# A change to a kernel

A Trainium2 kernel in Tile. Each change is traced through the code before it is run; then its result is given, and at the end why.

## The inputs

From the reference program:

~~~python
D_MODEL = 1024
BATCH = 1
SEQ = 1024
DEPTH = 2
N_MIXERS = 2
Q_BLOCK = 128
EPS = 1e-6
POS_OFFSET_MAX = 4096
MLA_HEADS = 16
MLA_NOPE = 64
MLA_ROPE = 32
MLA_V = 64
MLA_Q_RANK = 384
MLA_KV_RANK = 256
ROPE_BASE = 10000.0
MLA_GATE = MLA_HEADS * MLA_V
MLA_IN = MLA_Q_RANK + MLA_KV_RANK + MLA_ROPE + MLA_GATE
DIFF_HD = 64
DIFF_HEADS = D_MODEL // (2 * DIFF_HD)
DIFF_W = DIFF_HEADS * 2 * DIFF_HD
DIFF_IN = 4 * DIFF_W
N_MLA = (DEPTH + 1) // 2
N_DIFF = DEPTH // 2
kernel_name = "hybrid_mla_diffattn_adaln_encoder"
_drawn_inputs = setup_inputs
def setup_inputs(seed: int = 0) -> dict:
    key = jax.random.key(seed)
    ks = jax.random.split(key, 24)
    f32 = jnp.float32
    D = D_MODEL
    def nrm(k, shape, fan_in):
        return jax.random.normal(k, shape, f32) * (fan_in ** -0.5)
    def gain(k, shape):
        return 1.0 + 0.02 * jax.random.normal(k, shape, f32)
    x = jax.random.normal(ks[0], (BATCH, SEQ, D), f32)
    c = jax.random.normal(ks[1], (BATCH, D), f32)
    offs = jax.random.randint(ks[2], (BATCH, 1), 0, POS_OFFSET_MAX, dtype=jnp.int32)
    positions = (offs + jnp.arange(SEQ, dtype=jnp.int32)[None, :]).astype(jnp.int32)
    return {
        "x": x,
        "c": c,
        "positions": positions,
        "ada_w": nrm(ks[3], (DEPTH, D, 3 * D), D),
        "ada_b": 0.02 * jax.random.normal(ks[4], (DEPTH, 3 * D), f32),
        "norm_g": gain(ks[5], (DEPTH, D)),
        "mla_w_in": nrm(ks[6], (N_MLA, D, MLA_IN), D),
        "mla_q_norm_g": gain(ks[7], (N_MLA, MLA_Q_RANK)),
        "mla_w_q_up": nrm(ks[8], (N_MLA, MLA_Q_RANK, MLA_HEADS * (MLA_NOPE + MLA_ROPE)), MLA_Q_RANK),
        "mla_kv_norm_g": gain(ks[9], (N_MLA, MLA_KV_RANK)),
        "mla_w_kv_up": nrm(ks[10], (N_MLA, MLA_KV_RANK, MLA_HEADS * (MLA_NOPE + MLA_V)), MLA_KV_RANK),
        "mla_w_o": nrm(ks[11], (N_MLA, MLA_GATE, D), MLA_GATE),
        "diff_w_in": nrm(ks[12], (N_DIFF, D, DIFF_IN), D),
        "diff_lq1": 0.1 * jax.random.normal(ks[13], (N_DIFF, DIFF_HD), f32),
        "diff_lk1": 0.1 * jax.random.normal(ks[14], (N_DIFF, DIFF_HD), f32),
        "diff_lq2": 0.1 * jax.random.normal(ks[15], (N_DIFF, DIFF_HD), f32),
        "diff_lk2": 0.1 * jax.random.normal(ks[16], (N_DIFF, DIFF_HD), f32),
        "diff_head_g": gain(ks[17], (N_DIFF, 2 * DIFF_HD)),
        "diff_w_o": nrm(ks[18], (N_DIFF, DIFF_W, D), DIFF_W),
        "final_g": gain(ks[19], (D,)),
    }
def setup_inputs(seed=0):
    import zlib
    import numpy as np
    out = dict(_drawn_inputs(seed))
    spreads = {}
    factors = {'ada_b': 2.768,
     'norm_g': 5.533,
     'mla_q_norm_g': 8.0,
     'mla_kv_norm_g': 8.0,
     'diff_lq1': 3.784,
     'diff_lk1': 5.814,
     'diff_lq2': 3.726,
     'diff_lk2': 5.218,
     'diff_head_g': 8.0,
     'final_g': 2.822}
    for name, (base, spread) in spreads.items():
        noise = np.random.default_rng([zlib.crc32(name.encode()), seed]).standard_normal(out[name].shape)
        drawn = base * np.exp(spread * noise) if base else spread * noise
        out[name] = __import__('jax').numpy.asarray(drawn.astype(out[name].dtype))
    for name, factor in factors.items():
        out[name] = (out[name] * factor).astype(out[name].dtype)
    return out
~~~

## The kernel

This version passes the check below. Parts that the changes do not touch are left out, as marked.

~~~python
import math
from contextlib import ExitStack
import concourse.bass as bass
import concourse.tile as tile
from concourse import mybir
from concourse.masks import make_identity
F32 = mybir.dt.float32
F32R = mybir.dt.float32r
I32 = mybir.dt.int32
AF = mybir.ActivationFunctionType
ALU = mybir.AluOpType
AX = mybir.AxisListType
PSUM = bass.MemoryType.PSUM
DRAM = bass.MemoryType.DRAM
P = 128
# ... lines 16 to 46 left out
def body(tc, x, c, positions, ada_w, ada_b, norm_g, mla_w_in, mla_q_norm_g, mla_w_q_up,
         mla_kv_norm_g, mla_w_kv_up, mla_w_o, diff_w_in, diff_lq1, diff_lk1, diff_lq2,
# ... lines 49 to 51 left out
    with ctx:
# ... lines 53 to 55 left out
        psp = ctx.enter_context(tc.tile_pool(name="ps", bufs=2, space=PSUM))
# ... lines 57 to 64 left out
        def S_():
            return psp.tile([P, 2, 512], F32, tag="S", name=nm("S"))
        def T_():
            return psp.tile([P, 512], F32, tag="T", name=nm("T"))
        def A_():
            return psp.tile([P, 512], F32, tag="A", name=nm("A"))
# ... lines 71 to 74 left out
        V, A, G, T = nc.vector, nc.scalar, nc.gpsimd, nc.tensor
        f = lambda ap: ap.bitcast(F32)
        def hi(eng, o, i):
            if eng == "A":
                A.activation(o, i, AF.Copy)
            elif eng == "V":
                V.tensor_copy(o, i)
            else:
                G.tensor_scalar(o, i, 1.0, 1.0, op0=ALU.mult, op1=ALU.mult)
        def lo(eng, o, i, h):
            (V if eng == "V" else G).tensor_tensor(o, i, f(h), op=ALU.subtract)
        def rsqrt_steps(v, y, t):
            V.tensor_scalar(y.bitcast(I32), v.bitcast(I32), 1, None, op0=ALU.logical_shift_right)
            yield 1
            V.tensor_scalar(y.bitcast(I32), y.bitcast(I32), -1.0, 1597463007.0, op0=ALU.mult, op1=ALU.add)
            yield 1
            for _ in range(3):
# ... lines 92 to 95 left out
                V.scalar_tensor_tensor(y, t, 1.5, y, op0=ALU.add, op1=ALU.mult)
# ... lines 97 to 102 left out
        def mm3(ps, pairs, lh, ll, rh, rl):
            n = len(pairs)
            for i, k in enumerate(pairs):
# ... lines 106 to 108 left out
        class Rows:
# ... lines 110 to 112 left out
            def alloc(self, hf, js=range(4)):
                for j in js:
                    for z in range(2):
                        self.t[z, hf, j] = page((P, 2, 512), F32R, self.name)
            def half(self, z, k, hf):
                return self.t[z, hf, k // 2][:, k % 2, :]
            def tile(self, z, k, st):
                return self.half(z, k, st // 4)[:, (st % 4) * P:(st % 4 + 1) * P]
# ... lines 121 to 143 left out
        def small_columns():
            A.activation(ce, crow, AF.Tanh, scale=0.5)
            V.tensor_scalar(ce, ce, 0.5, 0.5, op0=ALU.mult, op1=ALU.add)
            V.tensor_tensor(ce, ce, crow, op=ALU.mult)
            tp = T_()
            T.transpose(tp[:, 0:8], ce, ident[0:8, 0:8])
            V.tensor_copy(cT, tp[:, 0:8])
            tp = T_()
# ... lines 152 to 158 left out
            tp = T_()
# ... lines 160 to 162 left out
        def norm_rows(src, e):
            norm_scale(src, row_sums(src), e)
# ... lines 165 to 169 left out
        def norm_scale(src, ss, e):
            ms = cl(4, "ms")
            V.tensor_scalar(ms, ss, 1.0 / D, EPS, op0=ALU.mult, op1=ALU.add)
            r = rsqrt(ms, 4)
            for j in range(4):
                (V if e[j % len(e)] == "V" else G).tensor_scalar(src[j], src[j], r[:, j:j + 1], 1.0, op0=ALU.mult, op1=ALU.mult)
        def transpose4(xn, kt, ps=T_):
            tp = ps()
            for j in range(4):
                T.transpose(tp[:, j * P:(j + 1) * P], xn[j][:, kt * P:(kt + 1) * P], ident)
            return tp
        def ada_acc(layer, part):
            def load(k):
                w = page(name="adaw")
                nc.sync.dma_start(w, ada_w[layer, k * P:(k + 1) * P, part * D:(part + 1) * D])
                return w
            ws = []
            for k in range(8 + AHEAD):
# ... lines 188 to 193 left out
                elif k > 0:
                    V.scalar_tensor_tensor(acc, ws[k], cT[:, k:k + 1], acc, op0=ALU.mult, op1=ALU.add)
                yield acc if k >= 0 else 1
        def ada_red(acc, red, part):
            for j in range(2):
                tp = T_()
                for i in range(4):
                    T.transpose(tp[:, i * P:(i + 1) * P], acc[:, (4 * j + i) * P:(4 * j + i + 1) * P], ident)
                V.tensor_reduce(red[:, part, 4 * j:4 * j + 4], tp.rearrange("p (a b) -> p a b", b=P),
                                axis=AX.X, op=ALU.add)
        def ada_cols(layer, accs):
            for part in range(2):
                for acc in ada_acc(layer, part):
                    yield
                accs.append(acc)
        def ada_cols_end(layer, accs, res):
            red = cst([P, 2, 8], f"ada{layer}")
            for part in range(2):
                ada_red(accs[part], red, part)
                yield
            b, a = red[:, 0, :], red[:, 1, :]
            V.tensor_tensor(red.rearrange("p a b -> p (a b)"), red.rearrange("p a b -> p (a b)"), ab[layer], op=ALU.add)
            V.scalar_tensor_tensor(a, a, 1.0, ng[layer], op0=ALU.add, op1=ALU.mult)
            res += [a, b]
        def ada_gate(layer):
            for acc in ada_acc(layer, 2):
                yield
            g = page(name="gate")
            nc.sync.dma_start(g[0:1, :], ada_b[layer:layer + 1, 2 * D:3 * D])
            yield
            V.tensor_tensor(acc[0:1, :], acc[0:1, :], g[0:1, :], op=ALU.add)
            yield
            for j in range(2):
                tp = A_()
# ... lines 228 to 243 left out
        def wsplit(raws, kn):
            tiles = []
            for raw in raws:
                shape = (P, kn, D // kn)
                h_, l_ = page(shape, F32R, "wh"), page(shape, F32R, "wl")
                hi("V", h_, raw)
# ... lines 250 to 252 left out
        def silu_of(ps, o, n):
            e = page(name="sig")[:, 0:n]
            A.activation(e, ps, AF.Tanh, scale=0.5)
            V.tensor_scalar(e, e, 0.5, 0.5, op0=ALU.mult, op1=ALU.add)
            V.tensor_tensor(o, ps, e, op=ALU.mult)
        def wo_load(w, k):
            raw = page(name="woraw")
            nc.sync.dma_start(raw, w[k * P:(k + 1) * P, :])
            return raw
        def wo_split(raw, e):
            h_, l_ = page(dt=F32R, name="woh"), page(dt=F32R, name="wol")
            hi(e, h_, raw)
            lo("P", l_, raw, h_)
            return h_, l_
        def o_split(oT, og, hf, k):
            src = og[k][:, hf * 512:(hf + 1) * 512]
            hi("A", oT.half(0, k, hf), src)
            lo("V", oT.half(1, k, hf), src, oT.half(0, k, hf))
        def out_k(ps, st, oT, wo, k, ns=(0, 1)):
            for n in ns:
                cn = slice(n * 512, (n + 1) * 512)
                o = ps[n] if isinstance(ps, tuple) else ps[:, n]
                T.matmul(o, oT.tile(0, k, st), wo[k][0][:, cn], start=k == 0, stop=False)
                T.matmul(o, oT.tile(0, k, st), wo[k][1][:, cn], start=False, stop=False)
                T.matmul(o, oT.tile(1, k, st), wo[k][0][:, cn], start=False, stop=k == 7)
        def out_mm(ps, st, oT, wo, ks):
            for n in range(2):
                for k in ks:
                    out_k(ps, st, oT, wo, k, (n,))
        def project_out(st, oT, wo, gate, res, o, ps=None):
            if ps is None:
                ps = S_()
                out_mm(ps, st, oT, wo, range(8))
            if isinstance(ps, tuple):
                for n in range(2):
                    sl = slice(n * 512, (n + 1) * 512)
                    V.tensor_tensor(o[:, sl], ps[n], gate[:, sl], op=ALU.mult)
            else:
                V.tensor_tensor(o, ps.rearrange("p a b -> p (a b)"), gate, op=ALU.mult)
            G.tensor_tensor(o, o, res, op=ALU.add)
        def pump(g, n=1):
            for _ in range(n):
                if next(g, 0) == 0:
                    return
        NL = LAT // 2
# ... lines 298 to 305 left out
        hT = Rows("hT")
        acc3 = []
        half = lambda ps, n: (ps[n][:, 0:NL] if isinstance(ps, tuple) else ps[:, n, 0:NL])
        def lat_mm(ps, st, ks):
            for n in range(2):
                for k in ks:
                    o = half(ps, n)
                    T.matmul(o, hT.tile(0, k, st), wlat(k, n, 0), start=k == 0, stop=False)
                    T.matmul(o, hT.tile(0, k, st), wlat(k, n, 1), start=False, stop=False)
                    T.matmul(o, hT.tile(1, k, st), wlat(k, n, 0), start=False, stop=k == 7)
        def ada_load(c):
            ws = []
            for kk in range(2):
                for part in (0, 1):
                    w = page((P, 4, 256), name="adaw")
                    nc.sync.dma_start(w, ada_w[0, kk * 512:(kk + 1) * 512, part * D + c * 256:part * D + (c + 1) * 256]
# ... lines 322 to 324 left out
        def wlat_load(c, ws):
            for kt in (2 * c, 2 * c + 1):
                w = page((P, 2, NL), name="wlat")
                nc.sync.dma_start(w.rearrange("p a b -> p (a b)"), mla_w_in[0, kt * P:(kt + 1) * P, 0:LAT])
                ws.append(w)
            return ws
        def ada_sums(c, ws):
            acc = accs[c] = page((P, 2, 256), name="acc")
            for k in range(8):
                for part in (0, 1):
                    w, a = ws[2 * (k // 4) + part][:, k % 4], acc[:, part]
                    if k == 0:
                        V.tensor_scalar(a, w, cT[:, 0:1], None, op0=ALU.mult)
                    else:
                        V.scalar_tensor_tensor(a, w, cT[:, k:k + 1], a, op0=ALU.mult, op1=ALU.add)
                yield 1
        def lat_weights(c, ws):
            for kt in (2 * c, 2 * c + 1):
                w = ws[4 + kt - 2 * c]
                for n in range(2):
                    hi("A", wlat(kt, n, 0), w[:, n])
                    lo("P", wlat(kt, n, 1), w[:, n], wlat(kt, n, 0))
        def ada_turn(c):
            tp = T_()
# ... lines 349 to 351 left out
        def ada_columns(c, tp):
            cs = slice(2 * c, 2 * c + 2)
            V.tensor_reduce(ab0[:, :, cs], tp.rearrange("p (q a b) -> p q a b", q=2, b=P), axis=AX.X, op=ALU.add)
            V.tensor_tensor(ab0[:, :, cs], ab0[:, :, cs], ab[0].rearrange("p (a b) -> p a b", b=8)[:, :, cs], op=ALU.add)
            V.scalar_tensor_tensor(ab0[:, 1, cs], ab0[:, 1, cs], 1.0, ng[0][:, cs], op0=ALU.add, op1=ALU.mult)
        def h0_tiles(c):
            for hf in range(2):
                hT.alloc(hf, (c,))
                for kt in (2 * c, 2 * c + 1):
                    sl = slice(hf * 512, (hf + 1) * 512)
                    t = page((P, 512), name="ht")
                    a, b = ab0[:, 1, kt:kt + 1], ab0[:, 0, kt:kt + 1]
                    A.activation(hT.half(0, kt, hf), xnT[kt][:, sl], AF.Identity, scale=a, bias=b)
                    A.activation(t, xnT[kt][:, sl], AF.Identity, scale=a, bias=b)
                    yield lambda kt=kt, hf=hf, t=t: lo("P" if kt % 2 or hf else "V", hT.half(1, kt, hf), t, hT.half(0, kt, hf))
# ... lines 367 to 372 left out
        with tc.manual_schedule(engines=MAN):
# ... lines 374 to 381 left out
            norm_scale(xt[0:4], ss[0], "VP")
            for hf in range(2):
                for kt in range(8):
                    o, tp = xnT[kt][:, hf * 512:(hf + 1) * 512], transpose4(xt[4 * hf:4 * hf + 4], kt, A_ if kt & 2 else T_)
                    if kt % 2 and hf == 0:
# ... lines 387 to 389 left out
                    if hf == 0 and kt == 3:
                        norm_scale(xt[4:8], ss[1], "VP")
# ... lines 392 to 394 left out
            acc3 += [S_(), S_(), (A_(), A_())]
            for c_ in range(4):
# ... lines 397 to 399 left out
                pump(sums, 1)
                ada_columns(c_, tp)
                lat_weights(c_, ws[c_])
                for fn in h0_tiles(c_):
                    pump(sums, 2)
                    fn()
                pump(sums, 9)
# ... lines 407 to 412 left out
        for i, v in enumerate(INV_FREQ):
# ... lines 414 to 417 left out
        for i, off in enumerate((0.25, 0.0)):
            kk, r = tr[:, 3], tr[:, 1 + i]
            V.tensor_scalar(kk, ang, 0.5 / math.pi, off, op0=ALU.mult, op1=ALU.add)
            V.tensor_scalar(kk, kk, ROUND, None, op0=ALU.add)
            V.tensor_scalar(kk, kk, ROUND, None, op0=ALU.subtract)
            src = ang
            for p in two_pi_parts():
                V.scalar_tensor_tensor(r, kk, -p, src, op0=ALU.mult, op1=ALU.add)
                src = r
            if off:
                V.tensor_scalar(r, r, 0.5 * math.pi, None, op0=ALU.add)
# ... lines 429 to 433 left out
        def latents(st):
# ... lines 435 to 440 left out
            else:
                ps = S_()
                lat_mm(ps, st, range(8))
            t = page((P, LAT), name="lat")
            if isinstance(ps, tuple):
                for n in range(2):
                    V.tensor_copy(t[:, n * NL:(n + 1) * NL], half(ps, n))
# ... lines 448 to 460 left out
            G.tensor_tensor(krs[:, j, 16:32], tmp[:, 32:48], tmp[:, 48:64], op=ALU.add)
        def lat_norm(hf):
            lat, sq, sk, krs = lats[hf]
            ms = cl(8, "msl")
            V.tensor_scalar(ms[:, 0:4], sq, 1.0 / QR, EPS, op0=ALU.mult, op1=ALU.add)
            V.tensor_scalar(ms[:, 4:8], sk, 1.0 / KVR, EPS, op0=ALU.mult, op1=ALU.add)
# ... lines 467 to 471 left out
            for i in range(5):
                tp = transpose4(lat, i, A_ if i % 2 else T_)
# ... lines 474 to 477 left out
                A.activation(latH[i][:, sl], tp, AF.Copy, scale=g)
                V.scalar_tensor_tensor(latL[i][:, sl], tp, g, f(latH[i][:, sl]), op0=ALU.mult, op1=ALU.subtract)
            tp = T_()
# ... lines 481 to 485 left out
            hi("A", Kh[0][NOPE:QK0, sl], tp[0:ROPE, :])
            V.tensor_tensor(Kl[0][NOPE:QK0, sl], tp[0:ROPE, :], f(Kh[0][NOPE:QK0, sl]), op=ALU.subtract)
        og = {}
        OGD = drp.tile([8, P, D], F32, name="OGD")
        def gate_load(m):
            og[m] = page(name="og")
            nc.sync.dma_start(og[m], OGD[m])
        def gate_tile(w):
# ... lines 494 to 496 left out
            ps = S_()
            for hf in range(2):
                mm3(ps[:, hf], range(8), lambda k: wh(k, al), lambda k: wlo(k, al),
                    lambda k: hT.half(0, k, hf), lambda k: hT.half(1, k, hf))
# ... lines 501 to 510 left out
        def trig_T(reps):
            res = []
            for rep in reps:
                dst = page(name="trigT")
                for hf in range(2):
                    tp = A_() if hf else T_()
# ... lines 517 to 519 left out
                res.append(dst)
            return res
# ... lines 522 to 531 left out
        def rope_split(raws):
            rwh, rwl = page((P, 3, 2, 8, 16), F32R, "rwh"), page((P, 3, 2, 8, 16), F32R, "rwl")
            for pr, raw in enumerate(raws):
                for X in range(2):
                    s_ = raw[:, :, :, NOPE + X * 16:NOPE + X * 16 + 16]
                    d_ = slice(2 * pr, 2 * pr + 2)
                    hi("P", rwh[:, :, X, d_, :], s_)
# ... lines 539 to 541 left out
        def rope_half(g, w, hf):
            sl = slice(hf * 512, (hf + 1) * 512)
            px = []
            for X in range(2):
                ps = A_()
# ... lines 547 to 556 left out
            G.tensor_tensor(m[:, 1], m[:, 1], m2[:, 1], op=ALU.add)
            hi("A", rh, m)
# ... lines 559 to 571 left out
        def v_split(raw):
            w = page((P, 2, 2, 256), F32R, "vw")
            for k in range(2):
                o = lambda z: w[:, z, k].rearrange("p (a b) -> p a b", b=64)
                hi("P", o(0), raw[:, k, :, 64:128])
                lo("P", o(1), raw[:, k, :, 64:128], o(0))
            return w
        def v_rows(qd, s2, psum=A_):
# ... lines 580 to 590 left out
            for i in range(4):
                t = Vt[4 * qd + i]
                hi("A", t[:, 2 * s2:2 * s2 + 2, 0:64], pv[:, :, i])
# ... lines 594 to 607 left out
        def qk_split(raw, kraw):
            qw = page((P, 2, 3, 2, 64), F32R, "qw")
            hi("P", qw[:, 0], raw[:, :, :, 0:64])
            lo("P", qw[:, 1], raw[:, :, :, 0:64], qw[:, 0])
            kw = page((P, 2, 2, 2, 64), F32R, "kw")
            hi("P", kw[:, 0], kraw[:, :, :, 0:64])
            lo("P", kw[:, 1], kraw[:, :, :, 0:64], kw[:, 0])
            return (lambda z, k: qw[:, z, k].rearrange("p a b -> p (a b)")), (lambda z, k: kw[:, z, k].rearrange("p a b -> p (a b)"))
        def q_half(pr, qw, hf, psum=A_):
# ... lines 617 to 619 left out
            for i in range(2):
# ... lines 621 to 625 left out
                A.activation(q[0:64, 0], src, AF.Copy, scale=SC0)
# ... lines 627 to 629 left out
        def k_half(pr, kw, hf, psum=A_):
# ... lines 631 to 633 left out
            for i in range(2):
                b = (2 * pr + i) % 3
                src = ps[i * 64:(i + 1) * 64, :]
                hi("A", Kh[b][0:64, sl], src)
# ... lines 638 to 641 left out
        def transpose_unit(p, pth, ptl, j, n):
            tp = T_()
            for i in range(4):
                kt = 4 * n + i
                T.transpose(tp[:, i * P:(i + 1) * P], p[:, kt * P:(kt + 1) * P], ident)
            return tp
        def split_unit(tp, pth, ptl, j, n):
            src = tp.rearrange("p (a b) -> p a b", b=P)
            o = slice(j * P, (j + 1) * P)
            hi("A", pth[n][:, :, o], src)
            V.tensor_tensor(ptl[n][:, :, o], src, f(pth[n][:, :, o]), op=ALU.subtract)
        class Unit0:
            def __init__(self, u):
                self.h, self.qt = divmod(u, 8)
            def scores(self):
# ... lines 657 to 659 left out
                self.ps = S_()
# ... lines 661 to 668 left out
            def softmax(self):
                l = cl(1, "l", 4)
                p = self.p = page(name="p")
                A.activation(p.rearrange("p (a b) -> p a b", b=512), self.ps, AF.Exp, bias=self.m, accum_out=l)
# ... lines 673 to 686 left out
        def pv0(h, ch):
            v = Vt[h]
            ps = A_()[:, 0:256]
            for z, t in enumerate((ch.h, ch.l)):
                for kt in range(8):
                    T.matmul(ps, v[:, kt, :], t[kt // 4][:, kt % 4, :], start=z + kt == 0, stop=z == 1 and kt == 7)
            return ps
        def out0(h, qc, ps):
# ... lines 695 to 699 left out
            V.tensor_tensor(t[r, :], ps[r, :], t[r, :], op=ALU.add)
            G.tensor_tensor(og[h // 2][r, sl], t[r, :], og[h // 2][r, sl], op=ALU.mult)
        fill = {}
        def at(step, fn):
            fill.setdefault(step, []).append(fn)
        W0 = {}
        for pr in range(1, H0 // 2):
            b = 16 * (pr - 1)
            at(b + 12, lambda pr=pr: gate_load(pr))
            at(b + 3, lambda pr=pr: W0.update({pr: qk_load(pr)}))
            at(b + 5, lambda pr=pr: W0.update({pr: qk_split(*W0[pr])}))
            for i, (which, hf) in enumerate((("k", 0), ("k", 1), ("q", 0), ("q", 1))):
                if which == "k":
                    at(b + 7 + 2 * i, lambda pr=pr, hf=hf: k_half(pr, W0[pr][1], hf))
                else:
                    at(b + 7 + 2 * i, lambda pr=pr, hf=hf: q_half(pr, W0[pr][0], hf))
        for qd in range(1, H0 // 4):
            b = 32 * qd - 16
            at(b - 3, lambda qd=qd: Vw.update({qd: v_load(qd)}))
            at(b - 1, lambda qd=qd: Vw.update({qd: v_split(Vw[qd])}))
            for i, s in enumerate((1, 3, 5, 15)):
                at(b + s, lambda qd=qd, i=i: v_rows(qd, i))
# ... lines 722 to 736 left out
        def dist_tile(qt, kph, kpl):
            d = page(name="dist")
            V.tensor_scalar(d, kph, posT[:, 8 + qt:9 + qt], 65536.0, op0=ALU.subtract, op1=ALU.mult)
            V.scalar_tensor_tensor(d, kpl, posT[:, 16 + qt:17 + qt], d, op0=ALU.subtract, op1=ALU.add)
            return d
        def lambda_load():
            lp = page((1, 8, 64), name="lrow")
            for i, ap in enumerate((diff_lq1, diff_lk1, diff_lq2, diff_lk2)):
                nc.sync.dma_start(lp[:, i, :], ap[0:1, :])
            return lp
        def lambda_row(lp):
            lsum, ltmp = cst([1, 2], "lsum"), lp[:, 4:6]
            for i in range(2):
                V.tensor_tensor(ltmp[:, i], lp[:, 2 * i], lp[:, 2 * i + 1], op=ALU.mult)
            V.tensor_reduce(lsum, ltmp, axis=AX.X, op=ALU.add)
            yield
            A.activation(lsum, lsum, AF.Exp)
            yield
            nlam1 = cst([1, 1], "nlam1")
            V.tensor_tensor(nlam1, lsum[:, 1:2], lsum[:, 0:1], op=ALU.subtract)
            V.tensor_scalar(nlam1, nlam1, -LINIT, None, op0=ALU.add)
            yield nlam1
        for st in range(5):
            latents(st)
        w = wsplit(*raws[0])
        raws.append(gload(1))
        reps = trig_rep()
        latents(5)
        lat_norm(0)
        latents(6)
        latents(7)
        accs1 = []
        def ada_all():
            yield from ada_cols(1, accs1)
            yield from ada_gate(0)
        ada = ada_all()
        rw, qraws, stores = None, None, []
        for m in range(8):
            if m == 6:
                qw, kw = qk_split(*qkw)
                Vw[0] = v_split(vw)
            raws.append(gload(m + 2))
            if m in (0, 3):
                qraws = rope_load(m // 3)
            pump(ada, 2)
            for fn in stores:
                fn()
            stores = []
# ... lines 785 to 791 stand in the diff
                cosT, sinT = trig_T(reps)
            if m in (1, 4):
                rw = rope_split(qraws)
            elif m in (2, 3, 5, 6):
                g, hf = divmod(m - 2 - (m > 4), 2)
                stores.append(lambda t=rope_half(g, rw, hf): rope_store(*t))
            if m == 4:
                vw, qkw = v_load(0), qk_load(0)
            if m == 6:
                for i in (1, 2):
                    Kh.append(page((QK0, D), F32R, "Kh"))
                    Kl.append(page((QK0, D), F32R, "Kl"))
                    nc.sync.dma_start(f(Kh[i][NOPE:QK0, :]), f(Kh[0][NOPE:QK0, :]))
                    nc.sync.dma_start(f(Kl[i][NOPE:QK0, :]), f(Kl[0][NOPE:QK0, :]))
                for hf in range(2):
                    k_half(0, kw, hf, T_)
                for hf in range(2):
                    q_half(0, qw, hf)
        for fn in stores:
            fn()
        gate_load(0)
        for i in range(4):
            v_rows(0, i, T_ if i % 2 else A_)
        NU = 8 * H0
        units = [Unit0(u) for u in range(NU)]
        chunks = [Chunk() for _ in range(NU // 2)]
        wo, wor, oT = [], [], Rows("oT")
        once = {}
        gg = ada_gate(1)
        for i in range(16):
            at(34 + 2 * i, lambda: pump(gg))
        at(NU - 2, lambda: once.update(gate=row_load(GD[0])))
        at(24, lambda: once.update(lp=lambda_row(lambda_load())))
        for i in range(3):
            at(27 + 2 * i, lambda: once.update(lam=next(once["lp"])))
        at(58, lambda: once.update(rows=key_rows_load()))
        at(60, lambda: once.update(keys=key_rows(*once["rows"])))
        for i in range(8):
            at(62 + 4 * i, lambda i=i: once.update(d=dist_tile(i, *once["keys"])))
            at(63 + 4 * i, lambda: A.activation(once["d"], once["d"], AF.Abs))
            at(64 + 4 * i, lambda i=i: nc.sync.dma_start(DD[i], once["d"]))
        ada1 = ada_cols_end(1, accs1, ab1)
        for i in (26, 28, 30):
            at(i, lambda: pump(ada1))
        for k in range(8):
            at(NU - 16 + 2 * k, lambda k=k: wor.append(wo_load(mla_w_o[0], k)))
            at(NU - 15 + 2 * k, lambda k=k: wo.append(wo_split(wor[k], "A")))
        at(NU - 4, lambda: oT.alloc(0))
        for k in range(7):
            at(NU - 4 + k // 2, lambda k=k: o_split(oT, og, 0, k))
        part = []
        with tc.manual_schedule(engines=MAN):
            for u in range(-2, NU + 2):
                if u + 2 < NU:
# ... lines 846 to 858 stand in the diff
                    units[u + 2].maximum()
                if 0 <= u < NU:
                    chunks[u // 2].split(units[u], tps)
                if done:
                    out0(ch // 4, ch % 4, ps)
                for fn in fill.get(u, ()):
                    fn()
        A1, B1 = ab1
        X1 = drp.tile([D, D], F32, name="X1")
        OD = drp.tile([H1, P, D], F32, name="OD")
        hT = Rows("hT")
        def res_tile(src, st):
            t = page(name="res")
            nc.sync.dma_start(t, src[st * P:(st + 1) * P, :])
# ... lines 873 to 890 stand in the diff
                self.h = h
                self.kk, self.v, self.qq = None, None, [None] * 2
        heads = [Head(h) for h in range(H1)]
        COLS = {"Q": 0, "K": D, "V": 2 * D, "G": 3 * D}
        def block_load(kind, h):
            raw = page((P, 8, P), name="wblk")
            c0 = COLS[kind] + h * P
            nc.sync.dma_start(raw, diff_w_in[0, :, c0:c0 + P].rearrange("(j p) n -> p j n", p=P))
            return raw
        def block_split(raw):
            h_, l_ = page((P, 8, P), F32R, "wbh"), page((P, 8, P), F32R, "wbl")
            hi("V", h_, raw)
            lo("P", l_, raw, h_)
            return h_, l_
        def block_mm(ps, w, hf, ks):
            for k in ks:
                a, b = hT.half(0, k, hf), hT.half(1, k, hf)
                T.matmul(ps, w[0][:, k], a, start=k == 0, stop=False)
                T.matmul(ps, w[0][:, k], b, start=False, stop=False)
                T.matmul(ps, w[1][:, k], a, start=False, stop=k == 7)
        def k_done(hd, hf, ps):
            if hf == 0:
                hd.kk = [page(dt=F32R, name="KK") for _ in range(2)]
            sl = slice(hf * 512, (hf + 1) * 512)
            for c_ in range(2):
                r, q = slice(c_ * 64, (c_ + 1) * 64), slice(64 - c_ * 64, 128 - c_ * 64)
                hi("A", hd.kk[c_][r, sl], ps[r, :])
            yield
            for c_ in range(2):
                r, q = slice(c_ * 64, (c_ + 1) * 64), slice(64 - c_ * 64, 128 - c_ * 64)
                t = hd.kk[c_]
                V.tensor_tensor(t[q, sl], ps[r, :], f(t[r, sl]), op=ALU.subtract)
        def q_done(hd, hf, ps):
            if hf == 0:
                hd.ql = page(dt=F32R, name="QL")
            t = hd.qq[hf] = page((P, 2, 512), F32R, "QQ")
            sl = slice(hf * 512, (hf + 1) * 512)
            sc = 0.125 * 2.0 ** (hd.h + 1)
            for c_ in range(2):
                r, q = slice(c_ * 64, (c_ + 1) * 64), slice(64 - c_ * 64, 128 - c_ * 64)
                A.activation(t[r, c_], ps[r, :], AF.Copy, scale=sc)
                A.activation(t[q, c_], ps[r, :], AF.Copy, scale=sc)
            yield
            for c_ in range(2):
                r = slice(c_ * 64, (c_ + 1) * 64)
                V.scalar_tensor_tensor(hd.ql[r, sl], ps[r, :], sc, f(t[r, c_]), op0=ALU.mult, op1=ALU.subtract)
        def v_done(hd, hf, ps):
            hd.vt = page((P, 512), name="vt")
            A.activation(hd.vt, ps, AF.Copy)
            yield
        def v_turn(hd, hf):
            tp = T_()
            for i in range(4):
                T.transpose(tp[:, i * P:(i + 1) * P], hd.vt[:, i * P:(i + 1) * P], ident)
            if hf == 0:
                hd.v = [page((P, 8, P), F32R, "V1") for _ in range(2)]
            src = tp.rearrange("p (a b) -> p a b", b=P)
            o = slice(4 * hf, 4 * hf + 4)
            hi("A", hd.v[0][:, o], src)
            V.tensor_tensor(hd.v[1][:, o], src, f(hd.v[0][:, o]), op=ALU.subtract)
        def g_done(hd, hf, ps):
            if hf == 0:
                hd.g = page(name="GT")
            g = hd.g[:, hf * 512:(hf + 1) * 512]
            A.activation(g, ps, AF.Tanh, scale=0.5)
            yield
            V.tensor_scalar(g, g, 0.5, 0.5, op0=ALU.mult, op1=ALU.add)
            V.scalar_tensor_tensor(g, ps, hg, g, op0=ALU.mult, op1=ALU.mult)
        DONE = {"Q": q_done, "K": k_done, "V": v_done, "G": g_done}
        o_split(oT, og, 0, 7)
        res = res_tile(x[0], 0)
        x1 = []
        oT.alloc(1)
        for st in range(4):
            rn = res_tile(x[0], st + 1)
            x1.append(out_rows0(st, res))
            res = rn
            for k in (2 * st, 2 * st + 1):
                o_split(oT, og, 1, k)
        nlam = cst([P, 1], "nlam")
        tp = T_()
# ... lines 972 to 978 stand in the diff
        for st in range(4, 8):
            rn = res_tile(x[0], st + 1) if st < 7 else None
            if 4 < st < 7:
                raws.append(block_load(FIRST[st - 5], 0))
            if st > 5:
                wb.append(block_split(raws[st - 6]))
            x1.append(out_rows0(st, res))
            res = rn
# ... lines 987 to 997 stand in the diff
                if hf == 0 and i == 1:
                    h1_half(xn, 1)
        class Unit1:
            def __init__(self, u):
                self.u = u
                self.h, self.qt = divmod(u, 8)
                self.ps, self.p, self.m = [None] * 2, [None] * 2, [None] * 2
            def scores(self, c_):
                hd = heads[self.h]
                q, k = hd.qq[self.qt // 4], hd.kk[c_]
                sl = slice((self.qt % 4) * P, (self.qt % 4 + 1) * P)
                r = slice(c_ * 64, (c_ + 1) * 64)
                ps = self.ps[c_] = S_()
                for n in range(2):
                    kn = slice(n * 512, (n + 1) * 512)
                    T.matmul(ps[:, n], q[:, c_, sl], k[:, kn], start=True, stop=False)
                    T.matmul(ps[:, n], hd.ql[r, self.qt * P:(self.qt + 1) * P], k[r, kn], start=False, stop=True)
            def maximum(self, c_):
                m = self.m[c_] = cl(1, "m1", 6)
                p = self.p[c_] = page(name="p")
                V.tensor_tensor_reduce(out=p, in0=self.ps[c_].rearrange("p a b -> p (a b)"), in1=dist[self.u],
                                       op0=ALU.subtract, op1=ALU.max, scale=1.0, scalar=-3.0e38, accum_out=m)
                V.tensor_scalar(m, m, -(2.0 ** -(self.h + 1)), None, op0=ALU.mult)
            def exp(self, c_):
                p = self.p[c_]
                if c_ == 1:
                    self.l1 = cl(1, "l1", 4)
                A.activation(p, p, AF.Exp, bias=self.m[c_], scale=2.0 ** -(self.h + 1),
                             accum_out=L0[self.h][:, self.qt:self.qt + 1] if c_ == 0 else self.l1)
            def ratio(self):
                V.reciprocal(self.l1, self.l1)
                V.scalar_tensor_tensor(self.l1, L0[self.h][:, self.qt:self.qt + 1], nlam, self.l1, op0=ALU.mult, op1=ALU.mult)
            def combine(self):
                p0, p1 = self.p
                G.tensor_scalar(p1, p1, self.l1, 1.0, op0=ALU.mult, op1=ALU.mult)
                G.tensor_tensor(p0, p0, p1, op=ALU.add)
                self.p = p0
        def pv1(acc, h, ch):
            v = heads[h].v
            ps = acc[:, 0:256]
            for j, (z, t) in enumerate(((0, ch.h), (1, ch.h), (0, ch.l))):
                for k in range(8):
                    T.matmul(ps, v[z][:, k, :], t[k // 4][:, k % 4, :], start=j + k == 0, stop=j == 2 and k == 7)
        def out1(h, qc, t):
            tp = T_()
# ... lines 1043 to 1048 left out
        def finish1(h):
            ss, l0, o = SS[h], L0[h], O1[h]
            ms, t, y = cl(8, "oms"), cl(8, "ort"), cl(8, "ory")
            V.tensor_tensor(ms, l0, l0, op=ALU.mult)
            yield 1
            V.tensor_scalar(ss, ss, 1.0 / P, None, op0=ALU.mult)
            yield 1
            V.scalar_tensor_tensor(ms, ms, EPS, ss, op0=ALU.mult, op1=ALU.add)
            yield 1
            yield from rsqrt_steps(ms, y, t)
            for qt in range(8):
                V.tensor_scalar(o[:, qt], o[:, qt], y[:, qt:qt + 1], None, op0=ALU.mult)
                if qt % 2:
                    yield 1
        def finish1b(h):
            o, g = O1[h], heads[h].g
            for n in range(2):
                tp = T_()
                for i in range(4):
                    T.transpose(tp[:, i * P:(i + 1) * P], o[:, 4 * n + i], ident)
                sl = slice(n * 512, (n + 1) * 512)
                V.tensor_tensor(g[:, sl], tp, g[:, sl], op=ALU.mult)
            if h < 6:
                nc.sync.dma_start(OD[h], g)
            else:
                og[h] = g
        og, O1, SS, L0, dist = {}, {}, {}, {}, {}
        wo, wor, oT = [], [], Rows("oT")
        NU = 8 * H1
        units = [Unit1(u) for u in range(NU)]
        chunks = [Chunk() for _ in range(NU // 2)]
        blocks = [("V", 0)]
        for h in range(1, H1):
            blocks += [("K", h), ("Q", h), ("V", h), ("G", h - 1)]
        blocks.append(("G", H1 - 1))
        NB = len(blocks)
        def dist_load(u):
            if u < NU:
                dist[u] = page(name="dist")
                nc.sync.dma_start(dist[u], DD[u % 8])
        wb = {0: block_split(raws[0])}
        for u in range(2):
            dist_load(u)
        LATE = 2 * NB - 1
        SH = -1
        DOUBLE = (48,51,54,57,)
        starts, nu = {}, 0
        for u in range(-1, NU + 1):
            n = 2 if u in DOUBLE else 1
            starts[u] = list(range(nu, nu + n))
            nu += n
        with tc.manual_schedule(engines=MAN):
            fin = iter(())
            pend, turn, outs = iter(()), None, None
            for u in range(-1, NU + 1):
                nxs = [units[v] for v in starts[u] if v < NU]
                for nx in nxs:
                    dist_load(nx.u + 2)
                b, hf = divmod(u + 1, 2)
                if hf == 1 and b + 2 < NB:
                    raws[b + 2] = block_load(*blocks[b + 2])
                for nx in nxs:
                    if nx.qt == 0:
                        O1[nx.h], SS[nx.h], L0[nx.h] = page((P, 8, P), name="o"), cl(8, "oss", 3), cl(8, "l0", 3)
                for nx in nxs[:1]:
                    nx.scores(0)
                    nx.scores(1)
                next(pend, 0)
                if outs:
                    t = cl(256, "ot")
                    A.activation(t, outs[2][:, 0:256], AF.Copy)
                for nx in nxs[:1]:
                    nx.maximum(0)
                    nx.exp(0)
                cur = 0 <= u < NU
                if cur:
                    tps = chunks[u // 2].transposes(units[u])
                for nx in nxs[:1]:
                    nx.maximum(1)
                    nx.exp(1)
                    next(pend, 0)
                    nx.ratio()
                    nx.combine()
                if cur:
                    chunks[u // 2].split(units[u], tps)
                for nx in nxs[1:]:
                    nx.scores(0)
                    nx.scores(1)
                    for c_ in range(2):
                        nx.maximum(c_)
                        nx.exp(c_)
                    nx.ratio()
                    nx.combine()
                next(pend, 0)
                blk = b < NB
                if blk:
                    kind, h = blocks[b]
                    ps = A_()
                    block_mm(ps, wb[b], hf, range(8))
                if turn:
                    v_turn(*turn)
                    turn = None
                if outs:
                    out1(outs[0], outs[1], t)
                    outs = None
                pump(fin, 4)
                if cur and u % 8 == 5 and u > 8:
                    pump(fin, 99)
                    finish1b(u // 8 - 1)
                if blk:
                    pend = DONE[kind](heads[h], hf, ps)
                    if kind == "V":
                        turn = heads[h], hf
                    if hf == 0 and b + 1 < NB:
                        wb[b + 1] = block_split(raws[b + 1])
                if cur and u % 2 == 1:
                    acc = A_()
                    pv1(acc, u // 8, chunks[u // 2])
                    outs = u // 8, (u // 2) % 4, acc
# ... lines 1168 to 1170 left out
                if 0 <= j < 4:
                    for k in (2 * j, 2 * j + 1):
                        wor.append(wo_load(diff_w_o[0], k))
                        if k < 6:
                            og[k] = page(name="og")
                            nc.sync.dma_start(og[k], OD[k])
                if j == 0:
                    oT.alloc(0, (0, 1))
                if j == 2:
                    oT.alloc(0, (2, 3))
                if 1 <= j < 4:
                    for k in (2 * j - 2, 2 * j - 1):
                        wo.append(wo_split(wor[k], "A"))
                        o_split(oT, og, 0, k)
                if j == 2:
                    part = [S_(), S_()]
                if j >= 2:
                    for k in (2 * j - 4, 2 * j - 3):
                        for st in range(2):
                            if k < 6:
                                out_k(part[st], st, oT, wo, k)
        kd = min(6, 2 * (NU - LATE - SH) - 2)
        fg = page(name="fg")
        nc.sync.dma_start(fg, final_g.unsqueeze(0).to_broadcast([P, D]))
        part.append((A_(), A_()))
        wo.append(wo_split(wor[6], "A"))
        wo.append(wo_split(wor[7], "A"))
        for k in range(8):
# ... lines 1199 to 1202 left out
            if k >= 6:
                o_split(oT, og, 0, k)
            for st in range(3):
                if st == 2 or k >= kd:
                    out_k(part[st], st, oT, wo, k)
        oT.alloc(1)
        for k in range(8):
            o_split(oT, og, 1, k)
        gate = row_load(GD[1])
        def rows_norm(st, o):
            ss = cl(1, "fss")
            A.activation(junk, o, AF.Square, accum_out=ss)
            V.tensor_scalar(ss, ss, 1.0 / D, EPS, op0=ALU.mult, op1=ALU.add)
# ... lines 1216 to 1218 left out
        res, last = res_tile(X1, 0), None
        for st in range(7):
            rn = res_tile(X1, st + 1)
            o = page(name="x2")
            project_out(st, oT, wo, gate, res, o, part[st] if st < 3 else None)
            res = rn
# ... lines 1225 to 1227 left out
        ps, ss, o = (A_(), A_()), cl(2, "fs2"), page(name="x2")
        for n in range(2):
            sl = slice(n * 512, (n + 1) * 512)
            for k in range(8):
                out_k(ps, 7, oT, wo, k, (n,))
            if n == 0:
                rows_norm(*last)
            V.tensor_tensor(o[:, sl], ps[n], gate[:, sl], op=ALU.mult)
            V.tensor_tensor(o[:, sl], o[:, sl], res[:, sl], op=ALU.add)
            A.activation(junk[:, sl], o[:, sl], AF.Square, accum_out=ss[:, n:n + 1])
            (G if n == 0 else V).tensor_tensor(o[:, sl], o[:, sl], fg[:, sl], op=ALU.mult)
        V.tensor_tensor(ss[:, 0:1], ss[:, 0:1], ss[:, 1:2], op=ALU.add)
        V.tensor_scalar(ss[:, 0:1], ss[:, 0:1], 1.0 / D, EPS, op0=ALU.mult, op1=ALU.add)
        r = rsqrt(ss[:, 0:1], 1)
        A.activation(o[:, 0:512], o[:, 0:512], AF.Copy, scale=r)
# ... lines 1243 to 1246 left out
INS=['x','c','positions','ada_w','ada_b','norm_g','mla_w_in','mla_q_norm_g','mla_w_q_up','mla_kv_norm_g','mla_w_kv_up','mla_w_o','diff_w_in','diff_lq1','diff_lk1','diff_lq2','diff_lk2','diff_head_g','diff_w_o','final_g']
def kernel(**inputs):
# ... lines 1249 to 1255 left out
    for name in INS:
        a = np.ascontiguousarray(inputs[name])
        arrays[f"in_{name}_dram"] = a
        args.append(nc.dram_tensor(f"in_{name}_dram", a.shape, mybir.dt.from_np(a.dtype), kind="ExternalInput").ap())
    args.append(nc.dram_tensor("out_0_dram", (1,1024,1024), mybir.dt.float32, kind="ExternalOutput").ap())
# ... lines 1261 to 1264 left out
~~~

## The check

Each version is built for the chip and then run in the instruction-level simulator with its race detector on. The run must end, and the outputs must be finite and agree with the reference within bounds. A version can fail by a data race, a semaphore race, a deadlock, NaN or inf, wrong values, a read of memory that it has not written, or a refusal by the build. The simulator fills memory that was never written with NaN and refuses most reads of bytes that still belong to an earlier tile. Tile gives a tile its slot at its first write; tiles of one tag take their slots in the order in which the code first writes them, while other ready work may be reordered; a deadlock over slots is found when the kernel is built.

## Change 1, to the kernel above

~~~diff
--- before.py
+++ after.py
@@ -785,7 +785,8 @@
             wn = wsplit(*raws[m + 1]) if m + 1 < 8 else None
             o = gate_tile(w)
             stores.append(lambda m=m, o=o: nc.sync.dma_start(OGD[m], o))
-            pump(ada, 3)
+            if m != 1:
+                pump(ada, 3)
             w = wn
             if m == 1:
                 lat_norm(1)
@@ -846,13 +847,17 @@
                     units[u + 2].scores()
                 if 0 <= u + 1 < NU:
                     units[u + 1].softmax()
-                if u == NU:
+                if u in (NU - 2, NU):
                     part.append(S_())
-                    out_mm(part[0], 0, oT, wo, range(7))
+                if u in (NU - 2, NU - 1):
+                    for k in (range(4) if u < NU - 1 else range(4, 7)):
+                        out_k(part[0], 0, oT, wo, k)
                 done = u % 2 == 0 and u >= 2
                 if done:
                     ch = u // 2 - 1
                     ps = pv0(ch // 4, chunks[ch])
+                if u == NU:
+                    out_mm(part[1], 1, oT, wo, range(7))
                 if 0 <= u < NU:
                     tps = chunks[u // 2].transposes(units[u])
                 if u + 2 < NU:
@@ -873,18 +878,22 @@
             return t
         def out_rows0(st, res):
             o = page(name="x1")
-            if st == 0:
-                out_mm(part[0], 0, oT, wo, (7,))
-            project_out(st, oT, wo, once["gate"], res, o, part[0] if st == 0 else None)
+            if st < 2:
+                out_mm(part[st], st, oT, wo, (7,))
+            project_out(st, oT, wo, once["gate"], res, o, part[st] if st < 2 else None)
             nc.sync.dma_start(X1[st * P:(st + 1) * P, :], o)
             return o
         def h1_half(xn, hf):
             hT.alloc(hf)
             for kt in range(8):
-                tp = transpose4(xn, kt)
+                tp = transpose4(xn, kt, (lambda: S_()[:, 0]) if kt & 2 else T_)
                 t = page((P, 512), name="ht")
-                A.activation(t, tp, AF.Identity, scale=A1[:, kt:kt + 1], bias=B1[:, kt:kt + 1])
-                hi("V", hT.half(0, kt, hf), t)
+                if kt % 2:
+                    V.tensor_scalar(t, tp, A1[:, kt:kt + 1], B1[:, kt:kt + 1], op0=ALU.mult, op1=ALU.add)
+                    hi("A", hT.half(0, kt, hf), t)
+                else:
+                    A.activation(t, tp, AF.Identity, scale=A1[:, kt:kt + 1], bias=B1[:, kt:kt + 1])
+                    hi("V", hT.half(0, kt, hf), t)
                 lo("V" if kt % 2 else "P", hT.half(1, kt, hf), t, hT.half(0, kt, hf))
         class Head:
             def __init__(self, h):
@@ -972,7 +981,7 @@
         T.matmul(tp[:, 0:1], ones[0:1, :], once["lam"], start=True, stop=True)
         V.tensor_copy(nlam, tp[:, 0:1])
         xn = x1
-        norm_rows(xn, "P")
+        norm_rows(xn, "VP")
         x1 = []
         FIRST = ["K", "Q"]
         raws, wb = [], []
@@ -987,11 +996,11 @@
             if st == 4:
                 h1_half(xn, 0)
         xn = x1
-        norm_rows(xn, "P")
+        norm_rows(xn, "VP")
         raws = {0: block_load("V", 0), 1: block_load("K", 1)}
         for hf in range(2):
             for i, kind in enumerate(FIRST):
-                ps = S_()[:, 0]
+                ps = A_()
                 block_mm(ps, wb[i], hf, range(8))
                 for _ in DONE[kind](heads[0], hf, ps):
                     pass
~~~

### Trace

**1. The hunks, in order.**
- H1: `pump(ada, 3)` is skipped at `m == 1`. Touches the step count of generator `ada`, hence `accs1`, the `adaw`/`acc`/`gate` pages and `GD[0]`.
- H2: `part[0] = S_()` moves from `u == NU` to `u == NU - 2`, with `out_k` for k 0..3 there and k 4..6 at `NU - 1`. A second `S_()` at `u == NU` takes `out_mm(part[1], 1, ..., range(7))`. Touches tag S, `oT`, `wo`.
- H3a: `out_rows0` finishes k = 7 from `part[st]` for `st < 2`.
- H3b: `h1_half` transposes into `S_()[:, 0]` when `kt & 2`. Odd `kt` swaps engines: VectorE scales, ScalarE copies.
- H4, H5a: `norm_rows(xn, "VP")`.
- H5b: the head-0 K and Q blocks use `A_()` instead of `S_()[:, 0]`.

**2. H1, counting `ada`.** `ws = []` followed by `for k in range(8 + AHEAD)` yields once a trip, so each `ada_acc` gives 8 + AHEAD yields. `ada_cols` gives 2(8 + AHEAD). `ada_gate` gives 8 + AHEAD plus two printed yields, then an unprinted tail. With N the number of yields, N ≥ 26 + 3·AHEAD, and finishing takes N + 1 calls of `next`.
`pump` returns when `next(g, 0) == 0`. A bare `yield` gives `None`, which is not 0, so pumping continues. Before: 8 × (2 + 3) = 40 calls. After: 37. No other printed line pumps `ada`.
Does the tail that writes `GD[0]` still run? A bound comes from the passing code: `gg = ada_gate(1)` gets 16 single pumps and its `GD[1]` is read by `row_load(GD[1])`. So with t tail yields, 8 + AHEAD + 2 + t + 1 ≤ 16, giving AHEAD + t ≤ 5. The need for `ada` is 27 + 3·AHEAD + t.
- AHEAD = 2: at most 33 + 3 = 36, within 37.
- AHEAD = 3: 36 + t, within 37 only for t ≤ 1.
- AHEAD = 4: 39 + t, allowed by the old 40 and beyond 37.

AHEAD and the tail (lines 16 to 46 and 228 to 243) are left out, so this stays open. `accs1` needs at most 2 × 12 + 1 = 25 calls and is filled either way.

**3. H2, which names exist when traced.** `NU = 8 * 16 = 128`. `fill` runs last in each trip, so trip u sees fills up to u − 1.
`wo_split` for k is at step 113 + 2k: k = 0 at 113, k = 3 at 119, k = 6 at 125, k = 7 at 127.
`oT.alloc(0)` is at 124, registered before `o_split` k at 124 + k // 2: k 0,1 at 124; 2,3 at 125; 4,5 at 126; 6 at 127.
- u = 126: k 0..3 need `wo[0..3]` and splits 0..3, all written by fill 125.
- u = 127: k 4, 5, 6 run at the top of the trip. `wo[6]` exists from 125. Splits 4 and 5 were issued in fill 126.
- Split 6 stands at `NU - 4 + 6 // 2` = 127, and the fill of trip 127 comes after this `out_k`.

**4. Following k = 6 at u = 127.** `out_k(part[0], 0, oT, wo, 6)` reads `oT.tile(0, 6, 0)`, which is `self.t[0, 0, 3][:, 0, :][:, 0:128]`, and `oT.tile(1, 6, 0)` from `self.t[1, 0, 3]`. Both tiles were named by `alloc(0)` at 124 with j = 0..3, so no Python error arises.
Who writes j = 3? Only `o_split` with k // 2 = 3: k = 6 in fill 127, and k = 7 in `o_split(oT, og, 0, 7)` after the loop. So the six matmuls for k = 6 are traced before any write to either tile.
In the old code `out_mm(..., range(7))` ran at u = 128, one trip after that fill. The move to `NU - 1` puts the read ahead of the writer. Dependencies follow trace order, so the matmul gets no wait on the later `hi("A", oT.half(0, 6, 0), src)`. At most the write is made to wait on the read. Could the unprinted lines 722 to 736 add an earlier split? The only printed scheduling of `o_split` for this `oT` is the loop over `range(7)`, and `oT` is created after those lines. The moving read therefore finds the tile unwritten on every schedule.

**5. What the read meets.** Tile gives a tile its slot at its first write, and here the first access is a read. If the kernel builds, the bytes were never written under this name: they are either untouched or still an earlier page's, which the simulator refuses. How the builder treats a read ahead of any write is not shown, and the Trainium skill does not say; a refusal at build cannot be excluded from the printed lines.

**6. H2, slots of tag S.** `bufs=2`, each `[P, 2, 512]` fp32 is two banks; S, T and A take 4 + 2 + 2 = 8 banks, unchanged. `scores` runs while u + 2 < 128, so the last is unit 127 at u = 125. At u = 126, unit 127's `softmax` is traced first; unit 126's tile was read by softmax at u = 125 and frees a slot for `part[0]`. At u = 128 `part[1]` takes unit 127's slot. Both are released by `project_out` for st 0 and 1, before `S_()` at st = 2. No cycle forms.

**7. H2 and H3a, accumulation.** `part[0]` gets `start=k == 0` once per bank n, then k up to 7 with `stop` at k = 7. n = 0 and n = 1 are separate banks, so the k-outer order clears nothing of the other group. `part[1]` at u = 128 reads `oT.tile(z, k, 1)` for k 0..6, half 0, columns 128..255, after fill 127; k = 7 follows `o_split(oT, og, 0, 7)`. This second group is sound.

**8. H3b.** kt = 2, 3, 6, 7 take fresh S tiles and write bank 0 only; each is read once and released. `V.tensor_scalar(t, tp, A1[...], B1[...])` has one PSUM tensor input and two fp32 pointer scalars, and computes `tp * A1 + B1` as the activation did. `hi("A", ...)` into an F32R tile already appears in `o_split`, from SBUF fp32. For odd kt, `lo("V", ...)` reads `t` and the ScalarE result, both written earlier in the trace. `h1_half(xn, 0)` follows `out_rows0(4)`, whose S tile has its reader traced already.

**9. H4, H5a.** `e[j % 2]` gives V, P, V, P; both engines multiply an SBUF page by `r[:, j:j + 1]`. The in-place write follows the `X1` store and the row sums in trace order.

**10. H5b.** `A_()` is `[P, 512]`, the shape `block_mm`, `k_done` and `q_done` used. Four tiles rotate through two slots, each drained by `DONE[kind]` in the same trip; `h1_half(xn, 1)` uses only T and S.

**11. Weighing.** Steps 6 to 10 close. Step 2 is open on unprinted lines, and a shortfall there would also surface as a read of unwritten `GD[0]` at step 126. The certain fault is step 4: at u = 127 the k = 6 matmuls read `oT.t[0, 0, 3]` and `oT.t[1, 0, 3]` before their first write in fill 127. The version is expected to fail on a read of memory not yet written, with a build refusal as the less likely form.

Verdict before the run: it reads memory that it has not written, or goes out of bounds (chance of passing: 4 in 100).

### Result

The version read memory that it had not written, or went out of bounds.

~~~text
RuntimeError: Attempt to read data for sbuf tensor oT_1639_8274 (id: 1095) accessed memory that's potentially conflicting with
  - woraw_1611_8179 (line 64, 
~~~

## Trying a fix

Step 4 found this fault: `oT_1639_8274` is likely the k = 6 page that `out_k` reads at u = 127, before fill 127 writes it; its bytes still belong to `woraw_1611_8179`. The message is cut after `line 64`. The k = 6 matmuls must follow fill 127.

~~~diff
--- before.py
+++ after.py
@@ -850,6 +850,6 @@
                 if u in (NU - 2, NU):
                     part.append(S_())
-                if u in (NU - 2, NU - 1):
-                    for k in (range(4) if u < NU - 1 else range(4, 7)):
+                if u in (NU - 2, NU - 1, NU):
+                    for k in (range(4), range(4, 6), (6,))[u - NU + 2]:
                         out_k(part[0], 0, oT, wo, k)
                 done = u % 2 == 0 and u >= 2
~~~

The k = 6 read of `part[0]` now stands at u = 128, after fill 127 and at the place of the old `out_mm`, while k = 0 to 5 stay early. Pages keep their order of first writes, and the version with those early matmuls passed the build. k still runs 0 to 7 once per bank. What remains is the count of `ada` calls, 37 against left-out lines, and the later hunks, which the first fault may have hidden. Chance of passing: 85 in 100.

The patched version passed the check.

The pass bears out that the k = 6 matmuls must follow split 6, which stands in fill 127, and shows, on the simulator and not on a chip, that the later hunks hold together; none was tested alone. The patch cures the fault. It gives up one trip of the early work on `part[0]`, for k = 6 only. Moving split 6 to fill 126 was another place, since `wo[6]` exists from fill 125; it is untested. The patch moved only the k = 6 matmuls, and of `oT` they read only the tiles `t[0, 0, 3]` and `t[1, 0, 3]`, so `oT_1639_8274` is one of these two; the cut message does not show which.

## Why change 1 failed

The order comes from the code: `for fn in fill.get(u, ())` runs last in trip `u`, so a read at the top of a trip sees only the fills of earlier trips. The kernel before the change has the same `at(NU - 4 + k // 2, ...)` line, protected by `out_mm(part[0], 0, oT, wo, range(7))` at `u == NU`, after fill 127. A chip would be harmed too (not run): nothing makes those matmuls wait for the split, so stale bytes can enter the k = 6 term of rows 0 to 127.

The trace in hindsight. Steps 3 and 4 decided it. One word of step 4 is loose: it speaks of the "moving read", while `out_k` passes `oT.tile(...)` as the first input of `T.matmul`, the stationary operand, and `wo[k]` is the moving one. The fault is the same either way.

The first result settles step 5: the kernel built, and the read was refused in the simulator because its bytes belonged to an earlier page. Step 2 was left open on `AHEAD` and the tail of `ada_gate`. The patched version keeps the skipped `pump(ada, 3)` and passes, so 37 calls are enough to write `GD[0]`, though the left-out values stay unknown. Step 3 took 16 for `H0`, whose definition is left out; the order of fill and matmul is counted from `NU` and does not depend on that value. Steps 6 to 10 agree with the pass, which tested their hunks together.

To carry over. When a consumer is moved to an earlier trip of a loop whose producers are scheduled by step number, compute the producer's step for every index read, and check whether it runs before or after the consumer within the same trip.
